# A change to a kernel

A Trainium2 kernel in Tile. Each change is traced through the code before it is run; then its result is given, and at the end why.

## The inputs

From the reference program:

~~~python
D_MODEL = 1024
BATCH = 1
SEQ = 256
DEPTH = 2
GRID_W = 64
N_HEADS = 16
N_KV_HEADS = 4
HEAD_DIM = D_MODEL // N_HEADS
GROUP = N_HEADS // N_KV_HEADS
Q_BLOCK = 128
ROPE_THETA = 10000.0
ATTN_QKV = N_HEADS * HEAD_DIM + 2 * N_KV_HEADS * HEAD_DIM
GLA_HEADS = 4
GLA_DK = D_MODEL // 2 // GLA_HEADS
GLA_DV = D_MODEL // GLA_HEADS
GLA_QK = GLA_HEADS * GLA_DK
GLA_V = GLA_HEADS * GLA_DV
GATE_RANK = 16
GATE_TAU = 16.0
GLA_CHUNK = 64
GLA_IN = 2 * GLA_QK + 2 * GLA_V + 2 * GATE_RANK
D_FF = 4 * D_MODEL
N_MIXERS = 2
N_ATTN = (DEPTH + 1) // 2
N_GLA = DEPTH // 2
EPS = 1e-6
N_ATTN_HEADS = 8
ATTN_HEAD_DIM = 64
ATTN_WIDTH = N_ATTN_HEADS * ATTN_HEAD_DIM
MOBA_BLOCK = 256
MOBA_TOPK = 3
Q_CHUNK = 16
CONV_WIDTH = 512
CONV_K = 3
N_BRANCH = 2
SPLIT_SIZES = (ATTN_WIDTH, ATTN_WIDTH, ATTN_WIDTH, CONV_WIDTH, CONV_WIDTH, CONV_WIDTH, D_MODEL, D_MODEL)
IN_COLS = sum(SPLIT_SIZES)
SPLIT_POINTS = tuple(int(s) for s in np.cumsum(SPLIT_SIZES)[:-1])
PEER_HEADS = 8
def setup_inputs(seed=0):
    out = dict(first_inputs(seed))
    for name, value in second_inputs(seed + 1).items():
        if name != "x":
            out[name + "_2"] = value
    return out
def setup_inputs(seed=0):
    import zlib
    import numpy as np
    out = dict(_drawn_inputs(seed))
    spreads = {}
    factors = {'attn_q_norm': 3.731, 'attn_k_norm': 3.43, 'norm2_g_2': 2.878, 'final_g_2': 2.91}
    for name, (base, spread) in spreads.items():
        noise = np.random.default_rng([zlib.crc32(name.encode()), seed]).standard_normal(out[name].shape)
        drawn = base * np.exp(spread * noise) if base else spread * noise
        out[name] = __import__('jax').numpy.asarray(drawn.astype(out[name].dtype))
    for name, factor in factors.items():
        out[name] = (out[name] * factor).astype(out[name].dtype)
    return out
~~~

## The kernel

This version passes the check below. Parts that the changes do not touch are left out, as marked.

~~~python
import math
from contextlib import ExitStack
import numpy as np
import concourse.bass as bass
import concourse.tile as tile
from concourse import mybir
F32 = mybir.dt.float32
F32R = mybir.dt.float32r
F16 = mybir.dt.float16
U32 = mybir.dt.uint32
AF = mybir.ActivationFunctionType
ALU = mybir.AluOpType
AX = mybir.AxisListType
PSUM = bass.MemoryType.PSUM
PE = mybir.EngineType.PE
P = 128
T = 256
D = 1024
ND = D // P
EPS = 1e-6
NEG = -3.0e38
NI2 = 128
# ... lines 23 to 43 stand in the diff
        self.slots = [None] * len(stages)
    def push(self, unit=None):
        self.slots = [None if unit is None else (unit, None)] + self.slots[:-1]
        for k, slot in enumerate(self.slots):
            if slot is not None:
                self.slots[k] = (slot[0], self.stages[k](*slot))
    def drain(self):
        while any(s is not None for s in self.slots[:-1]):
            self.push()
class Net:
    def __init__(self, ctx, tc, a, out, stop):
        self.ctx, self.tc, self.nc, self.a, self.out, self.stop = ctx, tc, tc.nc, a, out, stop
        nc = self.nc
# ... lines 57 to 82 stand in the diff
    def chunk(self, src, n=1024):
        nc = self.nc
        raw = self.sp.tile([P, 1024], F32, tag="raw", name="raw", bufs=4)
        nc.sync.dma_start(out=raw[:, :n], in_=src)
# ... lines 87 to 90 left out
        return hi, lo
    def mm3(self, out, wh, wl, yh, yl, start, stop):
        mm = self.nc.tensor.matmul
# ... lines 94 to 106 stand in the diff
                    ci += 1
                    pos = 0
                    self.bg.step(share)
                w = slice(pos * P, pos * P + P)
                self.mm3(ps[:, :n], hi[:, w], lo[:, w], yh[:, k, :], yl[:, k, :], k == 0, k == nk - 1)
                pos += 1
            evac(b, ps[:, :n])
        return ci
    def lin_nat(self, src, c0, width, yh, yl, evac):
        per = 1024 // width
        ps = [self.mis() for _ in range(2)]
        for c in range(ND // per):
            hi, lo = self.chunk(src[c0 + c])
            for j in range(per):
                k = c * per + j
                w = slice(j * width, (j + 1) * width)
                for tb in range(2):
                    t = slice(tb * P, tb * P + P)
                    self.mm3(ps[tb][:, :width], yh[:, k, t], yl[:, k, t], hi[:, w], lo[:, w], k == 0, k == ND - 1)
        for tb in range(2):
            evac(tb, ps[tb][:, :width])
        return c0 + ND // per
    def split(self, src, hi, lo):
        self.nc.scalar.copy(out=hi, in_=src)
        self.nc.vector.tensor_sub(out=lo, in0=src, in1=hi)
    def split_scaled(self, src, g, hi, lo):
        self.nc.scalar.activation(out=hi, in_=src, func=AF.Copy, scale=g)
        self.nc.vector.scalar_tensor_tensor(out=lo, in0=src, scalar=g, in1=hi, op0=ALU.mult, op1=ALU.subtract)
    def mis(self):
        return self.mp.tile([P, 512], F32, tag="mis", name="mis")
# ... lines 137 to 149 stand in the diff
        r = self.scr.tile(list(ss.shape), F32, tag=name, name=name, bufs=bufs)
        nc.scalar.activation(out=r, in_=ss, func=AF.Sqrt, scale=1.0 / n, bias=self.cst["eps"])
        nc.vector.reciprocal(out=r, in_=r)
# ... lines 153 to 155 left out
    def gain(self, i, b):
        return self.cst["gains"][:, i * ND + b : i * ND + b + 1]
    def row_factor(self, r):
        nc = self.nc
        m = self.mis()
        rc = self.scr.tile([P, 2], F32, tag="rc", name="rc", bufs=1)
        for tb in range(2):
            nc.tensor.transpose(m[:, tb * P : tb * P + P], r[:, tb * P : tb * P + P], self.cst["ident"])
        nc.vector.tensor_copy(out=rc, in_=m[:, : 2 * P].rearrange("p (b k) -> p b k", b=2)[:, :, 0])
        return rc
    def norm_deferred(self, gi):
        for b in range(ND):
            self.split_scaled(self.x[:, b, :], self.gain(gi, b), self.yh[:, b, :], self.yl[:, b, :])
        return self.rstd(self.sumsq(self.xs(), self.cst["ones"]), D)
    def shift_cols(self, sh, yh, yl):
        nc = self.nc
        s2 = self.scr.tile([P, ND, 2], F32, tag="s2", name="s2", bufs=1)
# ... lines 173 to 190 left out
    def softmax_a(self, s, width, scale):
        nc = self.nc
        st = self.scr.tile([P, 4], F32, tag="smst", name="smst", bufs=4)
        mx, sm = st[:, 0:2], st[:, 2:4]
# ... lines 195 to 200 left out
        for j in range(2):
            nc.scalar.activation(out=p[:, j, :], in_=s[:, j, :], func=AF.Exp, bias=mx[:, j : j + 1],
                                 scale=scale if isinstance(scale, float) else scale[:, j : j + 1],
# ... lines 204 to 207 left out
        nc.vector.reciprocal(out=sm, in_=sm)
        for j in range(2):
            nc.vector.tensor_scalar_mul(p[:, j, :], p[:, j, :], sm[:, j : j + 1])
    def attention(self):
        nc, a, c = self.nc, self.a, self.cst
        with ExitStack() as st:
# ... lines 214 to 224 left out
            def rope(yg, dst):
                m = self.mis()
                nc.tensor.matmul(m[:, :T], lhsT=c["rperm"], rhs=yg, start=True, stop=True)
                y = self.scr.tile([P, T], F32, tag="hy", name="hy", bufs=2)
# ... lines 229 to 231 left out
            def ev_k(n, ps):
                y = self.scr.tile([P, T], F32, tag="ky", name="ky", bufs=2)
                nc.vector.tensor_mul(out=y, in0=ps, in1=r)
                rr = self.rstd(self.sumsq([y], c["bd64"]), 64, "hr", 2)
                yg = self.scr.tile([P, T], F32, tag="hg", name="hg", bufs=3)
                nc.scalar.activation(out=yg, in_=y, func=AF.Copy, scale=c["gains64"][:, 1:2])
                rope(yg, y)
                nc.vector.tensor_mul(out=y, in0=y, in1=rr)
                for i in range(2):
                    for j in range(2):
                        dst, src = kz[j * 64 : j * 64 + 64, 2 * n + i, j, :], y[i * 64 : i * 64 + 64, :]
                        if i == j:
# ... lines 244 to 272 stand in the diff
                s = self.mis()
                nc.tensor.matmul(s, lhsT=qT[:, b, tb * P : tb * P + P],
                                 rhs=kz[:, b // 2, :, :].rearrange("p j t -> p (j t)"), start=True, stop=True)
                return s
            def s1(u, s):
                b, tb = u
                return self.softmax_a(s.rearrange("p (j k) -> p j k", j=2), T, qs[:, tb, 2 * b : 2 * b + 2])
            def s2(u, ps):
                b, tb = u
                p, sm = ps
                self.softmax_b(p, sm)
                tr = self.mis().rearrange("p (j k q) -> p j k q", j=2, k=2)
                for j in range(2):
                    for kb in range(2):
                        nc.tensor.transpose(tr[:, j, kb, :], p[:, j, kb * P : kb * P + P], c["ident"])
                return tr
            def s3(u, tr):
                b, tb = u
                g = b // 2
                if tb == 0:
                    pTs[b] = self.scr.tile([P, 2, 2, T], F32, tag="pT", name="pT", bufs=2)
                pT = pTs[b]
                nc.scalar.copy(out=pT[:, :, :, tb * P : tb * P + P], in_=tr)
                if tb == 1:
                    o = self.mis()
# ... lines 298 to 307 left out
            self.lin(a["wattno"], 0, 8, 8, oh, ol, self.add_x)
    def mlp(self, l):
        nc, a = self.nc, self.a
        with ExitStack() as st:
            self.open_phase(st)
            hh = self.ph.tile([P, 32, T], F32R, tag="hh", name="hh")
            hl = self.ph.tile([P, 32, T], F32R, tag="hl", name="hl")
            r = self.norm_deferred(2 + l)
            r2 = self.scr.tile([P, T], F32, tag="r2", name="r2", bufs=1)
            nc.vector.tensor_mul(out=r2, in0=r, in1=r)
            def ev1(n, ps):
                s = self.scr.tile([P, T], F32, tag="ms", name="ms", bufs=3)
                rl = self.scr.tile([P, T], F32, tag="mr", name="mr", bufs=3)
                nc.scalar.activation(out=rl, in_=ps, func=AF.Relu)
                nc.vector.tensor_mul(out=s, in0=rl, in1=rl)
                self.split(s, hh[:, n, :], hl[:, n, :])
            def ev2(n, ps):
# ... lines 325 to 332 stand in the diff
            self.open_phase(st)
            ph = self.ph
            r = self.norm_deferred(1)
            for name in ("gmask", "greset", "gbias", "wgu"):
                self.load(ph, name)
# ... lines 338 to 344 left out
            oh, ol = self.yh, self.yl
            at = [[[ph.tile([P, P], F32, tag=f"at{h}_{i}_{d}", name="at") for d in range(2)] for i in range(2)]
                  for h in range(2)]
            for t in [x for h in at for i in h for x in i]:
                nc.gpsimd.memset(t, 0.0)
# ... lines 350 to 356 stand in the diff
            nc.vector.tensor_mul(out=zT, in0=ps[:32, :T], in1=r[:32, :])
            for i in range(8):
                m = self.mis()
                nc.tensor.matmul(m[:, :T], lhsT=c["wgu"][:, i * P : i * P + P], rhs=zT, start=True, stop=True)
                nc.scalar.activation(out=lg[:, i, :], in_=m[:, :T], func=AF.Identity, bias=c["gbias"][:, i : i + 1])
# ... lines 362 to 364 left out
            nc.scalar.activation(out=e, in_=e, func=AF.Exp, scale=-1.0)
            nc.scalar.activation(out=e, in_=e, func=AF.Ln, bias=c["one1"])
            B = [L[:, d * 4 * T : (d + 1) * 4 * T] for d in range(2)]
            for d in range(2):
# ... lines 369 to 372 left out
                nc.vector.tensor_tensor_scan(out=rev(B[d]), data0=c["greset"], data1=rev(e[:, s]), initial=0.0,
                                             op0=ALU.mult, op1=ALU.add)
            def ev_q(n, ps):
                nc.vector.scalar_tensor_tensor(out=qT[:, n, :], in0=ps, scalar=128.0 ** -0.5, in1=r,
                                               op0=ALU.mult, op1=ALU.mult)
            def ev_k(n, ps):
                nc.vector.tensor_mul(out=kT[:, n, :], in0=ps, in1=r)
            ci = self.lin(a["wgin"], 0, 4, 8, self.yh, self.yl, ev_q)
            ci = self.lin(a["wgin"], ci, 4, 8, self.yh, self.yl, ev_k)
            rc = self.row_factor(r)
# ... lines 383 to 411 left out
                        nc.tensor.transpose(tr[:, h, :], kd[:, h * T + tb * P : h * T + tb * P + P], c["ident"])
# ... lines 413 to 436 left out
            for h in range(4):
                cols = slice(h * 256, h * 256 + 256)
                states = [{}, {}]
                for d in range(2):
                    prev = None
                    for ch in ([0, 1, 2] if d == 0 else [3, 2, 1]):
# ... lines 443 to 445 left out
                        s = self.scr.tile([P, 256], F32, tag=f"st{d}_{ch}", name="st", bufs=2)
                        if prev is None:
                            nc.scalar.copy(out=s, in_=ck[:, :256])
                        else:
                            pos = ch * 64 + (63 if d == 0 else 0)
                            nc.vector.scalar_tensor_tensor(out=s, in0=prev, scalar=eb[d][:, h, pos : pos + 1],
                                                           in1=ck[:, :256], op0=ALU.mult, op1=ALU.add)
                        prev = s
                        states[d][ch + (1 if d == 0 else -1)] = s
                A = at[h % 2]
                for pr in range(2):
                    t = slice(pr * P, pr * P + P)
                    for d in range(2):
                        m = self.mis()
                        nc.tensor.matmul(m[:, :P], lhsT=ke[d][:, h, t], rhs=qe[d][:, h, t], start=True, stop=True)
                        nc.vector.copy_predicated(A[pr][d], c["gmask"][:, d * P : d * P + P].bitcast(U32), m[:, :P])
                ss = self.scr.tile([P, 2], F32, tag="oss", name="oss", bufs=2)
                os = []
                for pr in range(2):
                    o = self.mis()
                    with tc.manual_schedule(engines={PE}):
                        nc.tensor.matmul(o[:, :256], lhsT=A[pr][0], rhs=v[:, pr, cols], start=True, stop=False)
                        for d in range(2):
                            for ch in (2 * pr, 2 * pr + 1):
                                if ch in states[d]:
                                    rows = slice((ch % 2) * 64, (ch % 2) * 64 + 64)
# ... lines 472 to 478 stand in the diff
                tr = self.mis().rearrange("p (b t) -> p b t", b=2)
                for pr in range(2):
                    on = self.scr.tile([P, 256], F32, tag="on", name="on", bufs=3)
                    nc.vector.scalar_tensor_tensor(out=on, in0=os[pr][:, :256], scalar=rr[:, pr : pr + 1],
                                                   in1=sr[:, pr, cols], op0=ALU.mult, op1=ALU.mult)
                    for b in range(2):
                        nc.tensor.transpose(tr[:, b, pr * P : pr * P + P], on[:, b * P : b * P + P], c["ident"])
                for b in range(2):
                    self.split_scaled(tr[:, b, :], c["gains64"][:, 2 + b : 3 + b], oh[:, 2 * h + b, :], ol[:, 2 * h + b, :])
            self.lin(a["wgo"], 0, 8, 8, oh, ol, self.add_x)
    def ada_steps(self, pool):
        nc, a = self.nc, self.a
        cb = self.load(pool, "cb")
        def one(i):
            def go():
                raw = self.sp.tile([P, 1024], F32, tag="raw", name="raw", bufs=4)
                nc.sync.dma_start(out=raw, in_=a["wada"][i])
                nc.vector.tensor_tensor_reduce(out=raw, in0=raw, in1=cb, op0=ALU.mult, op1=ALU.add, scale=1.0,
                                               scalar=0.0, accum_out=self.mod[:, i : i + 1])
            return go
        def fin():
            m, g = self.mod, self.cst["gains"]
            nc.vector.tensor_add(out=m, in0=m, in1=self.cst["bada"])
            for l in range(2):
                for k, gi in ((1, 5), (4, 7)):
                    s = slice(l * 48 + k * 8, l * 48 + k * 8 + 8)
# ... lines 505 to 511 stand in the diff
        nc = self.nc
        self.shift_cols(sh, yh, yl)
        gf = self.cst["gains"][:, 4 * ND : 5 * ND]
        gg = self.scr.tile([P, ND], F32, tag="gg", name="gg", bufs=1)
        nc.vector.tensor_mul(out=gg, in0=gf, in1=gs)
        for b in range(ND):
            self.split_scaled(self.x[:, b, :], gg[:, b : b + 1], yh[:, b, :T], yl[:, b, :T])
        ss1 = self.sumsq(self.xs(), self.cst["ones"])
        ss2 = self.sumsq(self.xs(), self.cst["ones"], [gf[:, b : b + 1] for b in range(ND)])
        r1 = self.rstd(ss1, D)
        m = self.scr.tile([P, T], F32, tag="ffm", name="ffm", bufs=1)
# ... lines 523 to 526 left out
        for b in range(ND):
            nc.vector.scalar_tensor_tensor(out=self.x[:, b, :], in0=self.x[:, b, :], scalar=self.gain(4, b),
                                           in1=r1, op0=ALU.mult, op1=ALU.mult)
        return r2
    def mixer(self, l):
        nc, a, c = self.nc, self.a, self.cst
        with ExitStack() as st:
            self.open_phase(st, n=T + 2)
            ph = self.ph
            r = (self.first_final_norm if l == 0 else self.norm_ada)(self.modc(l, 1), self.modc(l, 0), self.yh, self.yl)
# ... lines 537 to 553 left out
            W = a["win"][l]
            def ev_k(n, ps):
# ... lines 556 to 564 left out
                    nc.tensor.transpose(tr[:, tb * P : tb * P + P], t[:, tb * P : tb * P + P], c["ident"])
# ... lines 566 to 573 left out
            def s1(u, s):
                b, tb = u
                w = P * (tb + 1)
                sm = self.scr.tile([P, 2, w], F32, tag=f"sm{tb}", name="sm", bufs=2)
# ... lines 578 to 582 left out
            def s2(u, ps):
                b, tb = u
                p, sm = ps
# ... lines 586 to 589 left out
                        nc.tensor.transpose(tr[:, j, kb, :], p[:, j, kb * P : kb * P + P], c["ident"])
                return tr
            def s3(u, tr):
                b, tb = u
                if tb == 0:
                    pTs[b] = [self.scr.tile([P, 2, T], F32, tag="pT0", name="pT0", bufs=2),
                              self.scr.tile([P, 2, P], F32, tag="pT1", name="pT1", bufs=2)]
# ... lines 597 to 612 left out
            def ev_q(n, ps):
                t, col = self.scaled(ps, r)
                nc.scalar.activation(out=qT[:, n, :], in_=t, func=AF.Identity, bias=col[:, 0:1])
                pipe.push((n, 0))
                pipe.push((n, 1))
# ... lines 618 to 649 left out
            def ev_o(n, ps):
                nc.vector.scalar_tensor_tensor(out=self.x[:, n, :], in0=ps, scalar=g1[:, n : n + 1],
                                               in1=self.x[:, n, :], op0=ALU.mult, op1=ALU.add)
            ci = 0
            for nblk, ev in ((4, ev_k), (4, ev_v), (4, ev_q), (4, ev_c), (4, ev_h), (4, ev_b), (8, ev_g(gc)), (8, ev_g(ga))):
                ci = self.lin(W, ci, nblk, 8, self.yh, self.yl, ev)
            self.lin(a["wcp"][l], 0, 8, 4, ych, ycl, ev_cp)
            self.lin(a["wap"][l], 0, 8, 4, yah, yal, ev_ap)
            self.lin(a["wout"][l], 0, 8, 8, mh, ml, ev_o)
    def top16(self, vals, work, ov, oi):
        V = self.nc.vector
        V.max(out=ov[:, 0:8], in_=vals)
        V.max_index(out=oi[:, 0:8], in_max=ov[:, 0:8], in_values=vals)
        V.match_replace(out=work, in_to_replace=ov[:, 0:8], in_values=vals, imm_value=NEG)
        V.max(out=ov[:, 8:16], in_=work)
        V.max_index(out=oi[:, 8:16], in_max=ov[:, 8:16], in_values=work)
    def pick_steps(self, tb, tm, fin):
        nc = self.nc
        V = nc.vector
        tv, ti = tm["tv"][tb], tm["ti"][tb]
        tif, bv, cand, c2, w1 = tm["tif"], tm["bv"], tm["cand"], tm["c2"], tm["w1"]
        bp, rr, pick, sm = tm["bp"], tm["rr"], tm["pick"], tm["sm"]
        steps = []
        def mk_cand():
            V.tensor_copy(out=tif, in_=ti)
            t4 = tv.rearrange("p (h s) k -> p h s k", s=2)
# ... lines 676 to 684 stand in the diff
            s = tm["s8"]
# ... lines 686 to 692 stand in the diff
                    V.tensor_scalar(out=rr, in0=bp, scalar1=4, scalar2=None, op0=ALU.logical_shift_right)
                else:
                    V.tensor_scalar(out=rr, in0=bp, scalar1=15, scalar2=None, op0=ALU.bitwise_and)
                V.tensor_copy(out=tm["rf"], in_=rr)
                io = tm["iota"][:, 0:16]
                V.tensor_tensor(out=w1, in0=tm["rf"].unsqueeze(3).to_broadcast([P, 8, 16, 16]),
                                in1=io.unsqueeze(1).unsqueeze(1).to_broadcast([P, 8, 16, 16]), op=ALU.is_equal)
            def b():
                t4 = tif.rearrange("p (h s) k -> p h s k", s=2)
                V.tensor_tensor(out=w1, in0=w1,
# ... lines 703 to 711 stand in the diff
        V = nc.vector
        with ExitStack() as st:
            tp = lambda s, name, **kw: s.enter_context(tc.tile_pool(name=name, bufs=kw.pop("bufs", 1), reuse_waits="tile", **kw))
            ap1 = tp(st, "ap1")
            gp = tp(st, "gp", bufs=2)
            sy = ExitStack()
            yp = tp(sy, "yp", side="right")
            hh = yp.tile([P, ND, T], F32R, tag="hh", name="hh")
# ... lines 720 to 729 stand in the diff
                  "rr": r3(carve(128, U32), 8), "rf": r3(carve(128), 8), "sm": r3(carve(128), 8), "s8": carve(8),
                  "c2": r3(carve(512), 2), "cand": r3(carve(2048), 8), "pick": [r3(carve(128), 8) for _ in range(2)],
                  "tv": [r3(carve(256), 16) for _ in range(2)], "ti": [r3(carve(256, U32), 16) for _ in range(2)]}
# ... lines 733 to 746 stand in the diff
                V.tensor_copy(out=i2T[:, cols], in_=m[:, P : 2 * P])
                V.tensor_scalar_mul(gT[:, cols], m[:, 2 * P : 3 * P], GSCALE)
                V.tensor_copy(out=gh[:, cols], in_=gT[:, cols])
                V.tensor_sub(out=gl[:, cols], in0=gT[:, cols], in1=gh[:, cols])
            with ExitStack() as s0:
                self.open_phase(s0, n=T + 2)
                r = self.norm_ada(self.modc(l, 4), self.modc(l, 3), self.yh, self.yl)
                gs, sh = self.modc(l, 4), self.modc(l, 3)
                def proper(b):
                    t = self.scr.tile([P, T], F32, tag="na", name="na", bufs=3)
                    V.scalar_tensor_tensor(out=t, in0=self.x[:, b, :], scalar=gs[:, b : b + 1], in1=r,
                                           op0=ALU.mult, op1=ALU.mult)
                    nc.scalar.activation(out=hh[:, b, :], in_=t, func=AF.Identity, bias=sh[:, b : b + 1])
                    V.scalar_tensor_tensor(out=hl[:, b, :], in0=t, scalar=sh[:, b : b + 1], in1=hh[:, b, :],
                                           op0=ALU.add, op1=ALU.subtract)
                def ev_q(n, ps):
                    t, col = self.scaled(ps, r)
                    q = self.scr.tile([P, T], F32, tag="pq", name="pq", bufs=2)
                    nc.scalar.activation(out=q, in_=t, func=AF.Identity, bias=col[:, 0:1])
                    m = self.mis()
# ... lines 767 to 789 stand in the diff
                nc.scalar.activation(out=A[i2 // HALF][:, i2 % HALF, :], in_=ps[:, :T], func=AF.Gelu_apprx_tanh)
            def gate_steps(half):
                def group(g):
# ... lines 793 to 795 left out
                    bc = lambda t, n: t[:, ts].rearrange("p (g k) -> p g k", k=4).unsqueeze(2).to_broadcast([P, ng, n, 4])
                    def one():
                        o1 = gp.tile([P, ng, P, 4], F16, tag="o1", name="o1", bufs=2)
                        V.tensor_tensor(out=o1, in0=iota4.unsqueeze(1).to_broadcast([P, ng, P, 4]), in1=bc(i1T, P),
                                        op=ALU.is_equal)
                        e = gp.tile([P, ng, HALF, 4], F16, tag="o2h", name="o2h", bufs=2)
                        V.tensor_tensor(out=e, in0=iota4[:, half * HALF : half * HALF + HALF, :].unsqueeze(1)
                                        .to_broadcast([P, ng, HALF, 4]), in1=bc(i2T, HALF), op=ALU.is_equal)
                        ol = gp.tile([P, ng, HALF, 4], F16, tag="o2l", name="o2l", bufs=2)
                        V.tensor_tensor(out=ol, in0=e, in1=bc(gl, HALF), op=ALU.mult)
                        V.tensor_tensor(out=e, in0=e, in1=bc(gh, HALF), op=ALU.mult)
                        cell["o"] = (o1, e, ol)
                    def two():
                        o1, oh, ol = cell["o"]
                        m = gps.tile([P, GT, HALF], F32, tag="gm", name="gm")
                        for j in range(GT):
                            l1 = o1[:, j // 4, :, j % 4]
                            nc.tensor.matmul(m[:, j, :], lhsT=l1, rhs=oh[:, j // 4, :, j % 4], start=True, stop=False)
# ... lines 814 to 820 stand in the diff
                hi, lo = self.chunk(a["ev"][l, i2])
                self.bg.step(share)
                wh = wp.tile([P, T], F32R, tag="wh", name="wh")
                wl = wp.tile([P, T], F32R, tag="wl", name="wl")
                self.split(A[i2 // HALF][:, i2 % HALF, :], wh, wl)
                last = i2 == NI2 - 1
                with tc.manual_schedule(engines={PE}):
                    for k in range(ND):
                        w = slice(k * P, k * P + P)
# ... lines 830 to 846 stand in the diff
            g2s = wp.tile([P, ND], F32, tag="g2s", name="g2s", bufs=1)
            V.tensor_scalar_mul(g2s, self.modc(l, 5), 1.0 / GSCALE)
            for k in range(ND):
                V.scalar_tensor_tensor(out=self.x[:, k, :], in0=vacc[k // 2][:, k % 2, :], scalar=g2s[:, k : k + 1],
                                       in1=self.x[:, k, :], op0=ALU.mult, op1=ALU.add)
    def finish(self, norm=True):
        nc = self.nc
        with ExitStack() as st:
            self.open_phase(st, y=False)
            if norm:
                r = self.rstd(self.sumsq(self.xs(), self.cst["ones"]), D)
                for b in range(ND):
                    nc.vector.scalar_tensor_tensor(out=self.x[:, b, :], in0=self.x[:, b, :], scalar=self.gain(9, b),
                                                   in1=r, op0=ALU.mult, op1=ALU.mult)
# ... lines 861 to 863 left out
    def run(self):
# ... lines 865 to 874 left out
        for name, f in stages:
            f()
            if name == "att":
                st = ExitStack()
# ... lines 879 to 892 left out
def _cat(*xs):
    return np.ascontiguousarray(np.concatenate(xs, axis=0))
def _pack(w):
    K, N = w.shape
    t = w.reshape(K // P, P, N // P, P).transpose(2, 0, 1, 3)
    t = t.reshape(-1, 8, P, P).transpose(0, 2, 1, 3)
    return np.ascontiguousarray(t).reshape(-1, P, 1024)
def _pack_nat(w):
    K, N = w.shape
    per = 1024 // N
    t = w.reshape(K // P // per, per, P, N).transpose(0, 2, 1, 3)
    return np.ascontiguousarray(t).reshape(-1, P, 1024)
def _cols(v):
    return np.ascontiguousarray(v.reshape(-1, P).T)
def _consts():
# ... lines 908 to 922 left out
    pos = np.where((i % 64 < 32)[:, None], (t // 64)[None, :], (t % 64)[None, :]).astype(f)
    ang = pos * inv[i % 16][:, None]
# ... lines 925 to 927 left out
    for tb in range(2):
# ... lines 929 to 931 left out
    j, cc = i[:, None], i[None, :]
    same = j // 64 == cc // 64
    c["gmask"] = np.concatenate([(same & (j <= cc)), (same & (j >= cc))], axis=1).astype(f)
    c["greset"] = np.tile((np.arange(1024) % 64 != 0).astype(f), (P, 1))
    c["ind2"] = (i[:, None] // 64 == np.arange(2)[None, :]).astype(f)
    c["iota"] = np.tile(np.arange(P, dtype=f), (P, 1))
    return c
def _layout(i):
    i = {k: np.asarray(v) for k, v in i.items()}
# ... lines 941 to 947 stand in the diff
    w = i["gla_w_in"][0]
    o["wgin"] = _cat(_pack(w[:, :1024]), _pack_nat(w[:, 1024:1536]), _pack_nat(w[:, 1536:2048]),
                     _pack_nat(w[:, 2048:2560]), _pack_nat(w[:, 2560:3072]))
# ... lines 951 to 956 left out
    o["wgo"] = _pack(i["gla_w_o"][0])
    o["gains"] = np.concatenate([_cols(i[k]) for k in ("norm_mix", "norm_mlp", "final_norm", "norm1_g_2", "norm2_g_2", "final_g_2")], axis=1)
    o["gains64"] = np.stack([np.tile(i["attn_q_norm"][0], 2), np.tile(i["attn_k_norm"][0], 2),
                             i["gla_out_norm"][0][:P], i["gla_out_norm"][0][P:]], axis=1)
    o["bada"] = _cols(i["b_ada_2"])
# ... lines 962 to 964 left out
    for l in range(2):
        w = i["w_in_2"][l]
        q, k, v, b, cg, hc, ga, gc = np.split(w, np.cumsum([512] * 6 + [1024])[:7], axis=1)
        win.append(_cat(_pack(k), _pack(v), _pack(q), _pack(cg), _pack(hc), _pack(b), _pack(gc), _pack(ga)))
    o["win"] = np.stack(win)
    o["convw"] = _cols(i["conv_w_2"])
    o["wap"] = np.stack([_pack(i["w_attn_proj_2"][l]) for l in range(2)])
    o["wcp"] = np.stack([_pack(i["w_conv_proj_2"][l]) for l in range(2)])
    o["wout"] = np.stack([_pack(i["w_out_2"][l]) for l in range(2)])
    o["wq"] = np.stack([_pack(i["w_query_2"][l]) for l in range(2)])
    o["skT"] = np.ascontiguousarray(i["sub_keys_2"].reshape(2, 16, P, P).transpose(0, 3, 1, 2))
    u = i["expert_u_2"].reshape(2, P, NI2, ND, P)
# ... lines 977 to 982 stand in the diff
    from concourse.bass_utils import run_bass_kernel_spmd
    arrays = _layout(inputs)
    nc = bacc.Bacc("TRN2", target_bir_lowering=False, num_devices=1)
# ... lines 986 to 993 left out
~~~

## The check

Each version is built for the chip and then run in the instruction-level simulator with its race detector on. The run must end, and the outputs must be finite and agree with the reference within bounds. A version can fail by a data race, a semaphore race, a deadlock, NaN or inf, wrong values, a read of memory that it has not written, or a refusal by the build. The simulator fills memory that was never written with NaN and refuses most reads of bytes that still belong to an earlier tile. Tile gives a tile its slot at its first write; tiles of one tag take their slots in the order in which the code first writes them, while other ready work may be reordered; a deadlock over slots is found when the kernel is built.

## Change 1, to the kernel above

~~~diff
--- before.py
+++ after.py
@@ -23,21 +23,25 @@
 HALF = NI2 // 2
 GT = 8
 GSCALE = 2.0 ** 15
+PACK = (("ones", 128), ("ident", 128), ("eps", 1), ("one1", 1), ("gains64", 4), ("bada", 96))
 class Bg:
     def __init__(self):
         self.q = []
-        self.pos = 0.0
+        self.credit = 0.0
     def add(self, steps):
         self.q.extend(steps)
     def step(self, share):
-        self.pos += share
-        while self.pos >= 1.0 and self.q:
-            self.q.pop(0)()
-            self.pos -= 1.0
+        if share <= 0.0:
+            return
+        self.credit = self.credit + share if self.q else 0.0
+        while self.q and self.credit >= self.q[0][0]:
+            c, f = self.q.pop(0)
+            self.credit -= c
+            f()
     def flush(self):
         while self.q:
-            self.q.pop(0)()
-        self.pos = 0.0
+            self.q.pop(0)[1]()
+        self.credit = 0.0
 class Pipe:
     def __init__(self, *stages):
         self.stages = stages
@@ -57,26 +61,29 @@
         pool = lambda name, bufs, **kw: ctx.enter_context(tc.tile_pool(name=name, bufs=bufs, **kw))
         self.cp = pool("cp", 1)
         self.sp = pool("sp", 3)
-        self.accp = pool("accp", 2, space=PSUM)
         self.bg = Bg()
         self.x = self.cp.tile([P, ND, T], F32, tag="x", name="x")
         self.cst = {}
+        self.load(self.cp, "gains", eng=nc.sync)
         for b in range(0, ND, 2):
             nc.sync.dma_start(out=self.x[:, b : b + 2, :], in_=a["xT"][:, b : b + 2, :])
-        for name in ("gains", "ones", "eps", "gains64", "ident", "one1", "bada"):
-            self.load(self.cp, name)
+        pk = self.load(self.cp, "pack")
+        pos = 0
+        for name, n in PACK:
+            self.cst[name] = pk[:, pos : pos + n]
+            pos += n
         self.mod = self.cp.tile([P, 96], F32, tag="mod", name="mod")
-    def load(self, pool, name, dt=F32):
+    def load(self, pool, name, dt=F32, eng=None):
         src = self.a[name]
         t = pool.tile(list(src.shape), dt, tag="c_" + name, name="c_" + name)
-        self.nc.scalar.dma_start(out=t, in_=src)
+        (eng or self.nc.gpsimd).dma_start(out=t, in_=src)
         self.cst[name] = t
         return t
     def open_phase(self, st, y=True, n=T):
         tc = self.tc
         self.ph = st.enter_context(tc.tile_pool(name="ph", bufs=1, reuse_waits="tile"))
         self.scr = st.enter_context(tc.tile_pool(name="scr", bufs=2, reuse_waits="tile"))
-        self.mp = st.enter_context(tc.tile_pool(name="mp", bufs=6, space=PSUM, reuse_waits="tile"))
+        self.mp = st.enter_context(tc.tile_pool(name="mp", bufs=8, space=PSUM, reuse_waits="tile"))
         if y:
             self.yh = self.ph.tile([P, ND, n], F32R, tag="yh", name="yh")
             self.yl = self.ph.tile([P, ND, n], F32R, tag="yl", name="yl")
@@ -94,13 +101,11 @@
         mm(out, lhsT=wh, rhs=yh, start=start, stop=False)
         mm(out, lhsT=wh, rhs=yl, start=False, stop=False)
         mm(out, lhsT=wl, rhs=yh, start=False, stop=stop)
-    def acc(self):
-        return self.accp.tile([P, 512], F32, tag="acc", name="acc")
     def lin(self, src, c0, nblk, nk, yh, yl, evac, share=0.0):
         ci, pos, hi, lo = c0, 8, None, None
         n = yh.shape[2]
         for b in range(nblk):
-            ps = self.acc()
+            ps = self.mis()
             for k in range(nk):
                 if pos == 8:
                     hi, lo = self.chunk(src[ci])
@@ -137,13 +142,16 @@
     def sumsq(self, blocks, lhsT, scales=None):
         nc = self.nc
         ps = self.mis()
+        tot = self.scr.tile([P, T], F32, tag="sqt", name="sqt", bufs=2)
         for b, src in enumerate(blocks):
-            sq = self.scr.tile([P, T], F32, tag="sq", name="sq", bufs=3)
+            sq = tot if b == 0 else self.scr.tile([P, T], F32, tag="sq", name="sq", bufs=2)
             if scales is None:
                 nc.scalar.activation(out=sq, in_=src, func=AF.Square)
             else:
                 nc.scalar.activation(out=sq, in_=src, func=AF.Square, scale=scales[b])
-            nc.tensor.matmul(ps[:, :T], lhsT=lhsT, rhs=sq, start=b == 0, stop=b == len(blocks) - 1)
+            if b:
+                nc.vector.tensor_add(out=tot, in0=tot, in1=sq)
+        nc.tensor.matmul(ps[:, :T], lhsT=lhsT, rhs=tot, start=True, stop=True)
         return ps[:, :T]
     def rstd(self, ss, n, name="rstd", bufs=2):
         nc = self.nc
@@ -244,29 +252,38 @@
                             nc.scalar.copy(out=dst, in_=src)
                         else:
                             nc.vector.tensor_copy(out=dst, in_=src)
-            self.lin(a["wqkv"], 0, 2, 8, self.yh, self.yl, ev_k)
-            rc = self.row_factor(r)
-            self.lin_nat(a["wqkv"], 2, 256, self.yh, self.yl,
-                         lambda tb, ps: nc.scalar.activation(out=v[:, tb, :], in_=ps, func=AF.Copy,
-                                                             scale=rc[:, tb : tb + 1]))
-            qss = self.mis().rearrange("p (b n) -> p b n", b=2)
+            qss = self.scr.tile([P, 2, 16], F32, tag="qss", name="qss", bufs=1)
+            qs = ph.tile([P, 2, 16], F32, tag="qs", name="qs")
             def ev_q(n, ps):
-                sq = self.scr.tile([P, T], F32, tag="sq", name="sq", bufs=3)
+                sq = self.scr.tile([P, T], F32, tag="sq", name="sq", bufs=2)
                 nc.scalar.activation(out=sq, in_=ps, func=AF.Square)
                 yg = self.scr.tile([P, T], F32, tag="hg", name="hg", bufs=3)
                 nc.scalar.activation(out=yg, in_=ps, func=AF.Copy, scale=c["gains64"][:, 0:1])
+                m = self.mis().rearrange("p (b n) -> p b n", b=2)
                 for tb in range(2):
-                    nc.tensor.matmul(qss[:, tb, 2 * n : 2 * n + 2], lhsT=sq[:, tb * P : tb * P + P], rhs=c["ind2"],
+                    nc.tensor.matmul(m[:, tb, 0:2], lhsT=sq[:, tb * P : tb * P + P], rhs=c["ind2"],
                                      start=True, stop=True)
                 rope(yg, qT[:, n, :])
-            self.lin(a["wqkv"], 4, 8, 8, self.yh, self.yl, ev_q)
-            qs = ph.tile([P, 2, 16], F32, tag="qs", name="qs")
-            rcb = rc.unsqueeze(2).to_broadcast([P, 2, 16])
-            nc.vector.tensor_mul(out=qs, in0=qss[:, :, 0:16], in1=rcb)
-            nc.vector.tensor_mul(out=qs, in0=qs, in1=rcb)
-            nc.scalar.activation(out=qs, in_=qs, func=AF.Sqrt, scale=1.0 / 64, bias=c["eps"])
-            nc.vector.reciprocal(out=qs, in_=qs)
-            nc.vector.scalar_tensor_tensor(out=qs, in0=qs, scalar=0.125, in1=rcb, op0=ALU.mult, op1=ALU.mult)
+                nc.vector.tensor_copy(out=qss[:, :, 2 * n : 2 * n + 2], in_=m[:, :, 0:2])
+            def q_scales(h0, h1):
+                w = h1 - h0
+                o = qs[:, :, h0:h1]
+                rcb = rc.unsqueeze(2).to_broadcast([P, 2, w])
+                nc.vector.tensor_mul(out=o, in0=qss[:, :, h0:h1], in1=rcb)
+                nc.vector.tensor_mul(out=o, in0=o, in1=rcb)
+                nc.scalar.activation(out=o, in_=o, func=AF.Sqrt, scale=1.0 / 64, bias=c["eps"])
+                nc.vector.reciprocal(out=o, in_=o)
+                nc.vector.scalar_tensor_tensor(out=o, in0=o, scalar=0.125, in1=rcb, op0=ALU.mult, op1=ALU.mult)
+            W = a["wqkv"]
+            self.lin(W, 0, 6, 8, self.yh, self.yl, ev_q)
+            self.lin(W, 6, 2, 8, self.yh, self.yl, ev_k)
+            rc = self.row_factor(r)
+            q_scales(0, 12)
+            self.lin_nat(W, 8, 256, self.yh, self.yl,
+                         lambda tb, ps: nc.scalar.activation(out=v[:, tb, :], in_=ps, func=AF.Copy,
+                                                             scale=rc[:, tb : tb + 1]))
+            self.lin(W, 10, 2, 8, self.yh, self.yl, lambda n, ps: ev_q(n + 6, ps))
+            q_scales(12, 16)
             pTs = {}
             def s0(u, _):
                 b, tb = u
@@ -325,8 +342,8 @@
                 s = self.scr.tile([P, T], F32, tag="ms", name="ms", bufs=3)
                 nc.vector.tensor_mul(out=s, in0=ps, in1=r2)
                 nc.vector.tensor_add(out=self.x[:, n, :], in0=self.x[:, n, :], in1=s)
-            self.lin(a["wmi"][l], 0, 32, 8, self.yh, self.yl, ev1, share=0.75)
-            self.lin(a["wmo"][l], 0, 8, 32, hh, hl, ev2, share=0.75)
+            self.lin(a["wmi"][l], 0, 32, 8, self.yh, self.yl, ev1, share=0.85)
+            self.lin(a["wmo"][l], 0, 8, 32, hh, hl, ev2, share=0.85)
     def gla(self):
         nc, a, c, tc = self.nc, self.a, self.cst, self.tc
         with ExitStack() as st:
@@ -350,7 +367,7 @@
             nc.gpsimd.memset(vz[0][64:, :, :], 0.0)
             nc.gpsimd.memset(vz[1][:64, :, :], 0.0)
             zh, zl = self.chunk(a["wz"], 256)
-            ps = self.acc()
+            ps = self.mis()
             for k in range(ND):
                 w = slice(k * 32, k * 32 + 32)
                 self.mm3(ps[:32, :T], zh[:, w], zl[:, w], self.yh[:, k, :], self.yl[:, k, :], k == 0, k == ND - 1)
@@ -472,7 +489,7 @@
                                     nc.tensor.matmul(o[rows, :256], lhsT=qe[d][:, h, ch * 64 : ch * 64 + 64],
                                                      rhs=states[d][ch], start=False, stop=False)
                         nc.tensor.matmul(o[:, :256], lhsT=A[pr][1], rhs=v[:, pr, cols], start=False, stop=True)
-                    sq = self.scr.tile([P, T], F32, tag="sq", name="sq", bufs=3)
+                    sq = self.scr.tile([P, T], F32, tag="sq", name="sq", bufs=2)
                     nc.scalar.activation(out=sq, in_=o[:, :256], func=AF.Square, accum_out=ss[:, pr : pr + 1])
                     os.append(o)
                 rr = self.rstd(ss, 256, "orr", 2)
@@ -505,7 +522,7 @@
                     gg = g[:, (gi + l) * ND : (gi + l) * ND + ND]
                     nc.vector.scalar_tensor_tensor(out=m[:, s], in0=m[:, s], scalar=1.0, in1=gg,
                                                    op0=ALU.add, op1=ALU.mult)
-        self.bg.add([one(i) for i in range(96)] + [fin])
+        self.bg.add([(1.14, one(i)) for i in range(96)] + [(0.5, fin)])
     def modc(self, l, k):
         return self.mod[:, l * 48 + k * 8 : l * 48 + k * 8 + 8]
     def first_final_norm(self, gs, sh, yh, yl):
@@ -676,9 +693,9 @@
             V.tensor_tensor(out=cand.rearrange("p h (i j) -> p h i j", j=16),
                             in0=t4[:, :, 0, :].unsqueeze(3).to_broadcast([P, 8, 16, 16]),
                             in1=t4[:, :, 1, :].unsqueeze(2).to_broadcast([P, 8, 16, 16]), op=ALU.add)
-        steps.append(mk_cand)
+        steps.append((2.4, mk_cand))
         for h in range(8):
-            steps.append(lambda h=h: self.top16(cand[:, h, :], c2[:, h % 2, :], bv[:, h, :], bp[:, h, :]))
+            steps.append((1.7, lambda h=h: self.top16(cand[:, h, :], c2[:, h % 2, :], bv[:, h, :], bp[:, h, :])))
         def soft():
             V.tensor_sub(out=sm, in0=bv, in1=bv[:, :, 0:1].to_broadcast([P, 8, 16]))
             nc.scalar.activation(out=sm, in_=sm, func=AF.Exp)
@@ -686,7 +703,7 @@
             V.reduce_sum(out=s, in_=sm, axis=AX.X)
             V.reciprocal(out=s, in_=s)
             V.tensor_mul(out=sm, in0=sm, in1=s.unsqueeze(2).to_broadcast([P, 8, 16]))
-        steps.append(soft)
+        steps.append((0.6, soft))
         def dec(side):
             def a():
                 if side == 0:
@@ -703,9 +720,9 @@
                                 in1=t4[:, :, side, :].unsqueeze(2).to_broadcast([P, 8, 16, 16]), op=ALU.mult)
             def cc():
                 V.reduce_sum(out=pick[side], in_=w1, axis=AX.X)
-            return [a, b, cc]
+            return [(2.6, a), (2.2, b), (2.2, cc)]
         steps += dec(0) + dec(1)
-        steps.append(lambda: fin(tb, pick[0], pick[1], sm))
+        steps.append((1.2, lambda: fin(tb, pick[0], pick[1], sm)))
         return steps
     def peer(self, l):
         nc, a, c, tc = self.nc, self.a, self.cst, self.tc
@@ -720,10 +737,10 @@
             hl = yp.tile([P, ND, T], F32R, tag="hl", name="hl")
             A = [None, ap1.tile([P, HALF, T], F32, tag="A1", name="A1")]
             big = A[1].rearrange("p a t -> p (a t)")
-            pos = [0]
+            pos = [HALF * T]
             def carve(n, dt=F32):
+                pos[0] -= n
                 t = big[:, pos[0] : pos[0] + n]
-                pos[0] += n
                 return t if dt == F32 else t.bitcast(dt)
             r3 = lambda t, h: t.rearrange("p (h k) -> p h k", h=h)
             tm = {"iota": carve(P), "tif": r3(carve(256), 16), "bv": r3(carve(128), 8), "bp": r3(carve(128, U32), 8),
@@ -733,14 +750,14 @@
             tm["w1"] = tm["cand"].rearrange("p h (k r) -> p h k r", r=16)
             skT = r3(carve(2048), 16)
             gT, g2 = carve(T), carve(T)
-            nc.scalar.dma_start(out=tm["iota"], in_=a["iota"])
-            nc.scalar.dma_start(out=skT, in_=a["skT"][l])
+            nc.gpsimd.dma_start(out=tm["iota"], in_=a["iota"])
+            nc.gpsimd.dma_start(out=skT, in_=a["skT"][l])
             iota4 = gp.tile([P, P, 4], F16, tag="iota4", name="iota4", bufs=1)
             V.tensor_copy(out=iota4, in_=tm["iota"].unsqueeze(2).to_broadcast([P, P, 4]))
             i1T, i2T, gh, gl = [gp.tile([P, T], F16, tag=f"ix{i}", name="ix", bufs=1) for i in range(4)]
             def fin(tb, p1, p2, sm):
                 cols = slice(tb * P, tb * P + P)
-                m = self.acc()
+                m = self.mis()
                 for i, src in enumerate((p1, p2, sm)):
                     nc.tensor.transpose(m[:, i * P : i * P + P], src.rearrange("p h k -> p (h k)"), c["ident"])
                 V.tensor_copy(out=i1T[:, cols], in_=m[:, 0:P])
@@ -767,23 +784,23 @@
                     for tb in range(2):
                         nc.tensor.matmul(m[:, tb * P : tb * P + P], lhsT=q[:, tb * P : tb * P + P], rhs=skT[:, n, :],
                                          start=True, stop=True)
-                    sc = self.scr.tile([P, 2, P], F32, tag="psc", name="psc", bufs=18)
+                    sc = A[1][:, n, :].rearrange("p (b k) -> p b k", b=2)
                     nc.scalar.copy(out=sc, in_=m[:, :T].rearrange("p (b k) -> p b k", b=2))
                     if n % 2:
                         proper(n // 2)
-                    self.bg.add([lambda tb=tb: self.top16(sc[:, tb, :], tm["c2"][:, tb, :P], tm["tv"][tb][:, n, :],
-                                                          tm["ti"][tb][:, n, :]) for tb in range(2)])
-                self.lin(a["wq"][l], 0, 16, 8, self.yh, self.yl, ev_q, share=1.6)
-                self.bg.flush()
+                    self.bg.add([(1.0, lambda tb=tb: self.top16(sc[:, tb, :], tm["c2"][:, tb, :P], tm["tv"][tb][:, n, :],
+                                                                tm["ti"][tb][:, n, :])) for tb in range(2)])
+                self.lin(a["wq"][l], 0, 16, 8, self.yh, self.yl, ev_q, share=1.0)
             self.bg.add(self.pick_steps(0, tm, fin) + self.pick_steps(1, tm, fin))
             ap0 = tp(st, "ap0")
             A[0] = ap0.tile([P, HALF, T], F32, tag="A0", name="A0")
             vp = tp(st, "vp", space=PSUM)
             gps = tp(st, "gps", bufs=2, space=PSUM)
+            self.mp = tp(st, "accp", bufs=2, space=PSUM)
             def u_block(i2, share):
                 hi, lo = self.chunk(a["ut"][l, i2])
                 self.bg.step(share)
-                ps = self.acc()
+                ps = self.mis()
                 for k in range(ND):
                     w = slice(k * P, k * P + P)
                     self.mm3(ps[:, :T], hi[:, w], lo[:, w], hh[:, k, :], hl[:, k, :], k == 0, k == ND - 1)
@@ -814,7 +831,7 @@
                             nc.tensor.matmul(m[:, j, :], lhsT=l1, rhs=ol[:, j // 4, :, j % 4], start=False, stop=True)
                         V.tensor_tensor(out=A[half][:, :, ts], in0=A[half][:, :, ts],
                                         in1=m.rearrange("p t i -> p i t"), op=ALU.mult)
-                    return [one, two]
+                    return [(1.65, one), (0.65, two)]
                 return [s for g in range(T // GT) for s in group(g)]
             vacc = [vp.tile([P, 2, T], F32, tag=f"va{i}", name=f"va{i}") for i in range(4)]
             def v_block(i2, share):
@@ -830,17 +847,16 @@
                         self.mm3(vacc[k // 2][:, k % 2, :], hi[:, w], lo[:, w], wh, wl,
                                  i2 == 0 and k % 2 == 0, last and k % 2 == 1)
             for i2 in range(HALF):
-                u_block(i2, 0.6)
-            self.bg.flush()
+                u_block(i2, 1.2)
             self.bg.add(gate_steps(0))
             for i2 in range(HALF, NI2):
-                u_block(i2, 1.02)
+                u_block(i2, 1.2)
             self.bg.flush()
             sy.close()
             wp = tp(st, "wp", bufs=3, side="right")
             self.bg.add(gate_steps(1))
             for i2 in range(HALF):
-                v_block(i2, 1.02)
+                v_block(i2, 1.17)
             self.bg.flush()
             for i2 in range(HALF, NI2):
                 v_block(i2, 0.0)
@@ -941,7 +957,7 @@
     o = _consts()
     o["xT"] = np.ascontiguousarray(i["x"][0].T.reshape(ND, P, T).transpose(1, 0, 2))
     w = i["attn_w_qkv"][0]
-    o["wqkv"] = _cat(_pack(w[:, 1024:1280]), _pack_nat(w[:, 1280:1536]), _pack(w[:, :1024]))
+    o["wqkv"] = _cat(_pack(w[:, :768]), _pack(w[:, 1024:1280]), _pack_nat(w[:, 1280:1536]), _pack(w[:, 768:1024]))
     o["wattno"] = _pack(i["attn_w_o"][0])
     o["wmi"] = np.stack([_pack(i["mlp_w_in"][l]) for l in range(2)])
     o["wmo"] = np.stack([_pack(i["mlp_w_out"][l]) for l in range(2)])
@@ -977,6 +993,7 @@
     o["ut"] = np.ascontiguousarray(u.transpose(0, 2, 4, 3, 1)).reshape(2, NI2, P, 1024)
     v = i["expert_v_2"].reshape(2, P, NI2, D)
     o["ev"] = np.ascontiguousarray(v.transpose(0, 2, 1, 3))
+    o["pack"] = np.concatenate([o.pop(n) for n, _ in PACK], axis=1)
     return o
 def kernel(**inputs):
     import concourse.bacc as bacc
~~~

### Trace

**Step 1. Diff in order.**
- `PACK`, `Bg`: queue entries become `(cost, f)`; `step` spends credit.
- `__init__`: `accp` goes; `gains` loads on sync, `pack` on gpsimd; six constants become column slices.
- `load`: default issuer scalar becomes gpsimd. `open_phase`: `mp` goes from 6 to 8 banks.
- `lin`, `gla` z product, `fin`, `u_block`: `acc()` becomes `mis()`.
- `sumsq`: squares are added on VectorE into tag `sqt`, then one matmul; `sq` bufs 3 to 2.
- `attention`: chunk order q0-5, k, v, q6-7; `qss` moves to SBUF; `q_scales` runs twice.
- `mlp` share 0.85; ada and pick steps get costs.
- `peer`: carve from the top of A1, `sc` in A1 blocks, two flushes gone, new PSUM pool, new shares.
- `_layout`: `wqkv` reordered, `pack` built.

**Step 2. Pack columns.** Widths are 128+128+1+1+4+96 = 358. `gains64` stacks four vectors of 128, so [128,4]. `bada` is added to `mod` [P,96], so 96 columns. `ones` and `ident` serve as [128,128] operands, `eps` and `one1` as one-column biases; their definitions are left out. The host concatenates in the same `PACK` order in which the kernel slices, and `o.pop` runs after all of them are set. The bytes are written by one DMA into one tile, so Tile orders the readers. Plain loads on the GpSimd queue are legal; the Trainium skill's DMA page lists no plain-copy restriction for software descriptors, and even a cast is allowed only there.

**Step 3. Does ada finish before `mod` is read?** The cost is 96·1.14 + 0.5 = 109.94. Each `mlp` makes 32 + 32 chunk calls, so two give 128·0.85 = 108.8. That runs 95 of the `one` steps, leaving `one(95)` and `fin`. The old code had 128·0.75 = 96.0 credits for 97 steps, so `fin` also remained, and no other printed lin before `mixer` has a share. A passing parent therefore needs a flush in the left-out `run` lines. Whether the `cb` pool is still open at that flush, where `one(95)` now reads `cb`, is not seen; those lines are not printed.

**Step 4. PSUM counts.** In phases, `mp` has 8 tiles of 2 KiB, which is all eight banks, and `accp` is gone. In `peer`, `s0` closes its `mp` first; then `vp` holds four tags of [P,2,256] fp32 = 4 banks, `gps` 2 of [P,8,64] = 2 banks, `accp` 2. The sum is 8. `self.mis()` looks up `self.mp` at call time, so `fin` and `u_block` get the new pool; the next `open_phase` replaces it.

**Step 5. Can sharing one tag deadlock?** A lin accumulator is live in code order from its first matmul to its evac, so one adds to the mis tiles live. The mis tiles fitted in 6, and 6 + 1 is within 8. By hand for the attention pipe: at k=0 live are s(u-1), s(u), tr(u-3); after k=1 s(u-1) ends; k=2 adds tr(u-2); k=3 ends tr(u-3) and adds o. That is at most about four. `lin_nat` holds two. In the two-buffer `peer` pool, `bg.step` runs before `ps` is first written, and `fin` reads its `m` before returning, so the tile ends without needing a later one. No cycle appears.

**Step 6. `sumsq`.** b=0: `sq` is `tot`, fully written by Square. b=1: new `sq`, then `tot += sq`. b=7: the same, then the matmul with start and stop. For `[y]` no add runs and `tot` goes straight in. The sum over partitions of the sum over blocks is the same quantity. `tot` has two buffers and each ends at its matmul, so `ss1` and `ss2` in the final norm fit. Both adds' inputs cover all partitions, so the quadrant rule on VectorE is not touched. `sq` growth net of `sqt` is +1 KiB per phase, small.

**Step 7. Attention indices.** `_pack` gives one chunk per 128 columns at K=1024: q 0-767 is chunks 0-5, k 6-7, v with width 256 has `per` = 4 so chunks 8-9, q 768-1023 is 10-11. The calls read `W,0,6`, `W,6,2`, `W,8`, `W,10,2`, which match. `ev_q(n + 6, ps)` writes `qT` blocks 6 and 7 and `qss` columns 12-15. `q_scales(0,12)` reads columns 0-11, written by n=0..5; `rc` is bound just before. `m` puts two start matmuls in one bank at columns 0-1 and 256-257; the second clears only bits, as the PSUM page says, and nothing accumulates afterwards. The copy reads exactly those four columns. Every `qs` column is written before the pipe.

**Step 8. Carve against `sc`.** Printed carves: 128+256+128+128 = 640; with rr, rf, sm, s8 1032; c2 1544; cand 3592; pick 3848; tv and ti 4872; skT 6920; gT and g2 7432. The lowest start is 16384 − 7432 = 8952, inside block 34. `sc` uses blocks 0-15, columns 0-4095. They are disjoint. skT is bounded by its own carve and loaded before `ev_q`.

**Step 9. Do A1 gelu writes destroy selection data, now that the flush is gone?** In `lin`, share 1.0: block 0 finds an empty queue; blocks 1-15 run one step each, so 17 of 32 remain. One pick list costs 2.4 + 13.6 + 0.6 + 14.0 + 1.2 = 31.8; two are 63.6. Total 80.6 against 1.2 per `u_block`. The 17 top16 steps end by call 15 (18.0), at i2=14. At i2=63 the credit is 76.8, so 3.8 remains: the last part of dec plus `fin`. Call 68 (81.6), i2=67, finishes. By then blocks 0-3 of A1 are overwritten at i2=64-66 and 67 follows; these are `sc` 0-3, already consumed. The carve region is first hit at block 34, i2=98. Thirty blocks of slack remain.

**Step 10. Gate order.** `gate_steps(0)` is queued after all of A0 is written and behind `fin`, so `i1T`, `gh`, `gl` are complete. It costs 32·2.3 = 73.6; the loop covers most and `flush` covers the rest before `sy.close()`. For half 1, 64·1.17 = 74.88, then `flush`, before `v_block(64)` reads A1. The carried top16 steps read `sc`, `tm` only, none of the closed `scr`; the lambdas bind `sc` and `n` per `ev_q` call.

**Step 11. Weighing.** No fault was found in the printed lines. The riskiest new access is the pick reads of A1 without the flush, closed by `u_block(i2, 1.2)` against a cost of 80.6 and the top-down `pos[0] -= n`. What remains open is unseen: another use of `acc` or `sq` with three buffers, and the place of the `cb` pool's close. The forecast is a pass.

Verdict before the run: it passes the check (chance of passing: 84 in 100).

### Result

The version passed the check.

## Why change 1 passed

A near version was refused by the build:

~~~text
AssertionError: In a pool, same tags must have the same bufs, align_bytes and offset, but bufs 3 != 2 or align_bytes 32 != 32 or offset None != None for sq
  line 1007, in kernel: tile_kernel(tc, a, out)
  line 908, in tile_kernel: Net(ctx, tc, a, out, stop).run()
  line 892, in run: f()
  line 492, in gla: sq = self.scr.tile([P, T], F32, tag="sq", name="sq", bufs=3)
~~~

From that version to this one:

~~~diff
--- before.py
+++ after.py
@@ -490,5 +490,5 @@
                                                      rhs=states[d][ch], start=False, stop=False)
                         nc.tensor.matmul(o[:, :256], lhsT=A[pr][1], rhs=v[:, pr, cols], start=False, stop=True)
-                    sq = self.scr.tile([P, T], F32, tag="sq", name="sq", bufs=3)
+                    sq = self.scr.tile([P, T], F32, tag="sq", name="sq", bufs=2)
                     nc.scalar.activation(out=sq, in_=o[:, :256], func=AF.Square, accum_out=ss[:, pr : pr + 1])
                     os.append(o)
~~~

The place where the change could most easily break is the lowered buffer count of tag `sq`. `gla` opens its phase with `open_phase`, which makes one `scr` pool, and calls `norm_deferred(1)`. That reaches `sumsq`, whose tile is now `tag="sq", name="sq", bufs=2`. Later in the same phase the per-head loop asks `self.scr` for `sq` again. The message states the rule: within a pool, equal tags must have equal bufs, align_bytes and offset.

The near version left `bufs=3` on that second site and was refused with "bufs 3 != 2 ... for sq", its trace naming the line in `gla`. This version writes `bufs=2` there, and so does the `sq` line in `ev_q` of `attention`, which also asks `self.scr` for the tag. In the passing kernel before the change, all three printed sites said 3, so they agreed.

The dropped flushes hold by code order and the carve from the top of `A1`. Selection ends at `i2` = 67 and the lowest carved column, 8952, lies in block 34, first overwritten at `i2` = 98.

On a chip. No chip run of this version is shown, and a pass in the simulator leaves that open.

The trace in hindsight. Step 9 decided the data-lifetime question, and its costs (31.8, 80.6, 81.6) recount. One slip there: "blocks 0-3 of A1 are overwritten at i2=64-66". Those three calls write blocks 0-2; block 3 is written at `i2` = 67, after that call's background step. The verdict is unaffected.

The `sq` agreement, the risk that the near run exposes, was never closed. Step 1 files it under `sumsq` only and omits the `sq` edits in `ev_q` and in the per-head loop of `gla`, step 6 counts only space, and step 11 leaves a three-buffer `sq` open as "unseen", though the `ev_q` and `gla` sites are printed. The pass settles that doubt, and that of a leftover `acc` call on a path that is built. Step 3 rests on left-out `run` lines for the flush and for `cb`.

To carry over. When a change alters the buffer count of a tile tag in a shared helper, list every other site that asks for that tag in a pool the helper also uses, and check that all state the same count.
